# A change to a kernel

A Trainium2 kernel in raw Bass. Each change is traced through the code before it is run; then its result is given, and at the end why.

## The inputs

From the reference program:

~~~python
D_MODEL = 1024
BATCH = 1
SEQ = 512
DEPTH = 2
HEAD_DIM = 64
FOX_HEADS = 6
DIFF_HEADS = 4
DIFF_QK_DIM = 32
DIFF_V_DIM = 64
DSA_HEADS = 6
DSA_KV_DIM = 64
IDX_HEADS = 4
IDX_DIM = 64
DSA_TOPK = 256
ROPE_THETA = 500000.0
ROPE_FRACTION = 4
Q_BLOCK = 128
NORM_EPS = 1e-6
FFN_HIDDEN = -(-8 * D_MODEL // (3 * 256)) * 256
MIX_WIDTH = FOX_HEADS * HEAD_DIM + DIFF_HEADS * DIFF_V_DIM + DSA_HEADS * HEAD_DIM
SPLIT_SIZES = (
    FOX_HEADS * HEAD_DIM,
    FOX_HEADS * HEAD_DIM,
    FOX_HEADS * HEAD_DIM,
    FOX_HEADS,
    DIFF_HEADS * 2 * DIFF_QK_DIM,
    DIFF_HEADS * 2 * DIFF_QK_DIM,
    DIFF_HEADS * DIFF_V_DIM,
    DSA_HEADS * HEAD_DIM,
    DSA_KV_DIM,
    DSA_KV_DIM,
    IDX_HEADS * IDX_DIM,
    IDX_DIM,
    IDX_HEADS,
)
IN_WIDTH = sum(SPLIT_SIZES)
GRID_W = 64
CTX_LEN = 256
ROPE_THETA_2 = 10000.0
A_HEADS = 8
A_KV_HEADS = 2
A_WINDOW = 128
A_BLOCK = 128
B_HEADS = 8
B_Q_LORA = 384
B_KV_LORA = 256
B_NOPE = 64
B_ROPE = 32
B_V = 64
B_BLOCK = 128
def setup_inputs(seed=0):
    out = dict(first_inputs(seed))
    for name, value in second_inputs(seed + 1).items():
        if name != "x":
            out[name + "_2"] = value
    return out
def setup_inputs(seed=0):
    import zlib
    import numpy as np
    out = dict(_drawn_inputs(seed))
    spreads = {}
    factors = {'attn_norm': 4.018,
     'fox_qn': 8.0,
     'fox_kn': 8.0,
     'diff_qn': 8.0,
     'diff_kn': 8.0,
     'diff_lk1': 4.837,
     'diff_lq2': 2.741,
     'diff_subln': 8.0,
     'dsa_qn': 8.0,
     'dsa_kn': 8.0,
     'ffn_norm': 4.813,
     'ctx_2': 3.185,
     'ada_b_2': 8.0,
     'norm_g_2': 8.0,
     'a_sink_2': 8.0,
     'b_q_norm_g_2': 8.0,
     'b_w_uq_2': 5.306,
     'b_kv_norm_g_2': 8.0,
     'c_rpb_2': 8.0}
    for name, (base, spread) in spreads.items():
        noise = np.random.default_rng([zlib.crc32(name.encode()), seed]).standard_normal(out[name].shape)
        drawn = base * np.exp(spread * noise) if base else spread * noise
        out[name] = __import__('jax').numpy.asarray(drawn.astype(out[name].dtype))
    for name, factor in factors.items():
        out[name] = (out[name] * factor).astype(out[name].dtype)
    return out
~~~

## The kernel

This version passes the check below. Parts that the changes do not touch are left out, as marked.

~~~python
from contextlib import ExitStack
import numpy as np
import concourse.bass as bass
from concourse import mybir
F32 = mybir.dt.float32
F32R = mybir.dt.float32r
ALU = mybir.AluOpType
ACT = mybir.ActivationFunctionType
AX = mybir.AxisListType
ds = bass.ds
P = 128
DM = 1024
# ... lines 13 to 41 left out
ROWS = [("fox_qn", 64), ("fox_kn", 64), ("diff_qn", 32), ("diff_kn", 32), ("dsa_qn", 64), ("dsa_kn", 64),
# ... lines 43 to 114 left out
def build_program(nc, I, consts, out):
    ctx = ExitStack()
    with ctx:
# ... lines 118 to 151 left out
        R = X0 + KD * S * 4
# ... lines 153 to 233 left out
        mask_tables = [at(f"mask_table{i}", [P, 2, 14, 64], F32, R + 7168 * i) for i in range(4)]
# ... lines 235 to 281 left out
        sems = {}
        def semaphore(name):
            sems[name] = ctx.enter_context(nc.semaphore(name))
            return sems[name]
        class Signals:
            pass
        sig = Signals()
        sig.x_loaded = semaphore("x_loaded")
        sig.x_half0 = semaphore("x_half0")
        sig.x_half1 = semaphore("x_half1")
        sig.consts = semaphore("consts")
        sig.pad_done = semaphore("pad_done")
        sig.pad_store = semaphore("pad_store")
        sig.out_stored = semaphore("out_stored")
        sig.out_scaled = semaphore("out_scaled")
        sig.w_high_done = semaphore("w_high_done")
        sig.w_low_done = semaphore("w_low_done")
        sig.w_used = semaphore("w_used")
        sig.bank_done = semaphore("bank_done")
        sig.evac_act = semaphore("evac_act")
        sig.evac_vec = semaphore("evac_vec")
        sig.sq_ready = semaphore("sq_ready")
        sig.sq_added = semaphore("sq_added")
        sig.ctx_copied = semaphore("ctx_copied")
        sig.gate_scaled = semaphore("gate_scaled")
        sig.silu_scaled = semaphore("silu_scaled")
        sig.sum_step = semaphore("sum_step")
        sig.root_ready = semaphore("root_ready")
        sig.inv_ready = semaphore("inv_ready")
        sig.full_ready = semaphore("full_ready")
        sig.part_high = semaphore("part_high")
        sig.part_low = semaphore("part_low")
        sig.ctx_part = semaphore("ctx_part")
        sig.staged_ready = semaphore("staged_ready")
        sig.qk_bank = semaphore("qk_bank")
        sig.qk_ready = semaphore("qk_ready")
        sig.scores_ready = semaphore("scores_ready")
        sig.max_ready = semaphore("max_ready")
        sig.probs_ready = semaphore("probs_ready")
        sig.probs_turned = semaphore("probs_turned")
        sig.turned_ready = semaphore("turned_ready")
        sig.turned_second = semaphore("turned_second")
        sig.sum_inverse = semaphore("sum_inverse")
        sig.o_ready = semaphore("o_ready")
        sig.o_done = semaphore("o_done")
        sig.eps_ready = semaphore("eps_ready")
        sig.parts_squared = semaphore("parts_squared")
        sig.parts_summed = semaphore("parts_summed")
        sig.parts_rooted = semaphore("parts_rooted")
        sig.parts_ready = semaphore("parts_ready")
        sig.gate_signed = semaphore("gate_signed")
        sig.gate_logs = semaphore("gate_logs")
        sig.gate_ready = semaphore("gate_ready")
        sig.gates_summed = semaphore("gates_summed")
        sig.gate_copied = semaphore("gate_copied")
        sig.gate_low = semaphore("gate_low")
        sig.idx_rotated = semaphore("idx_rotated")
        sig.z_store0 = semaphore("z_store0")
        sig.z_store1 = semaphore("z_store1")
        sig.z_load0 = semaphore("z_load0")
        sig.silu_ready = semaphore("silu_ready")
        sig.prod_ready = semaphore("prod_ready")
        sig.bias_load0 = semaphore("bias_load0")
        sig.bias_load1 = semaphore("bias_load1")
        sig.bias_raw0 = semaphore("bias_raw0")
        sig.bias_raw1 = semaphore("bias_raw1")
        sig.bias_masked = semaphore("bias_masked")
        sig.bias_stored = semaphore("bias_stored")
        sig.pool_prep = semaphore("pool_prep")
        sig.mod_ready = semaphore("mod_ready")
        sig.side_landed = semaphore("side_landed")
        sig.ada_landed0 = semaphore("ada_landed0")
        sig.ada_landed1 = semaphore("ada_landed1")
        sig.ada_half = semaphore("ada_half")
        sig.ada_added = semaphore("ada_added")
        sig.ada_done = semaphore("ada_done")
        sig.ada_taken = semaphore("ada_taken")
        sig.cond_ready = semaphore("cond_ready")
        sig.x_turned = semaphore("x_turned")
        sig.w_gated = semaphore("w_gated")
        sig.gate_stored = semaphore("gate_stored")
        sig.gate_landed = semaphore("gate_landed")
        sig.x_copied = semaphore("x_copied")
        sig.idx_staged = semaphore("idx_staged")
        sig.idx_turned = semaphore("idx_turned")
        sig.idx_copied = semaphore("idx_copied")
        sig.idx_scores = semaphore("idx_scores")
        sig.idx_relu = semaphore("idx_relu")
        sig.idx_used = semaphore("idx_used")
        sig.combined = semaphore("combined")
        sig.inverse_wide = semaphore("inverse_wide")
        sig.qk_high = semaphore("qk_high")
        sig.wide_ready = semaphore("wide_ready")
        sig.o_scaled = semaphore("o_scaled")
        sig.fold_ready = semaphore("fold_ready")
        sig.fold_taken = semaphore("fold_taken")
        sig.pair_squared = semaphore("pair_squared")
        sig.pair_summed = semaphore("pair_summed")
        sig.pair_rooted = semaphore("pair_rooted")
        sig.pair_inverse = semaphore("pair_inverse")
        sig.pair_wide = semaphore("pair_wide")
        sig.pair_done = semaphore("pair_done")
        sig.keep_ready = semaphore("keep_ready")
        sig.half_scored = semaphore("half_scored")
        sig.sink_ready = semaphore("sink_ready")
        sig.sink_exp = semaphore("sink_exp")
        sig.rope_staged = semaphore("rope_staged")
        sig.keys_staged = semaphore("keys_staged")
        sig.pair_staged = semaphore("pair_staged")
        names = list(sems)
        landed = [ctx.enter_context(nc.semaphore(f"w_landed{i}")) for i in range(2)]
        vec_chain, act_chain, pool_chain, pe_chain, sp_chain = (
            ctx.enter_context(nc.semaphore(n)) for n in ("vec_steps", "act_steps", "pool_steps", "pe_steps", "sp_steps"))
# ... lines 395 to 423 left out
        def claim(e, bank):
            if bank in bank_free:
                name, value = bank_free[bank]
                e.wait_ge(sems[name], value)
# ... lines 428 to 564 left out
        class Modulation:
# ... lines 566 to 568 left out
            def load(self, e, B, L, g):
                for half, free in enumerate(("ada_half", "ada_added")):
                    e.wait_ge(sems[free], B[free] + g)
                    src = by_k(I["ada_w_2"], 4 * half, 4, slice(512 * g, 512 * g + 512), L)
                    e.dma_start(ada_w[:, 4 * half:4 * half + 4, :], src).then_inc(sems[f"ada_landed{half}"], 16)
            def multiply(self, e, B, g, half, ch):
                e.wait_ge(sems[f"ada_landed{half}"], B[f"ada_landed{half}"] + 16 * (g + 1))
# ... lines 576 to 607 left out
        class Part:
            def __init__(self, c, heads, width, at_, gains, turn):
                self.c, self.heads, self.width, self.at, self.gains, self.turn = c, heads, width, at_, gains, turn
# ... lines 611 to 615 left out
        class InProduct(Product):
# ... lines 617 to 636 left out
            def load(self, e, B, L, i, j):
# ... lines 638 to 642 left out
                dst, at_ = w_raw[j % 2][:, 0:4 * n].rearrange("p (k c) -> p k c", k=4), 0
                for r, (a, b) in enumerate(ranges):
# ... lines 645 to 647 left out
                    e.dma_start(dst[:, :, at_:at_ + b - a], by_k(I["w_in"], 4 * j, 4, slice(a, b), L)).then_inc(landed[j % 2] if last else sig.side_landed, 16)
                    at_ += b - a
# ... lines 650 to 906 left out
        class Evac:
# ... lines 908 to 910 left out
            def need(self, e, B, st, r):
                if r < st.all_banks - 1:
                    e.wait_ge(sig.bank_done, B["bank_done"] + r + 1)
                else:
                    e.wait_ge(sig.w_used, B["piece"] + B.get("odd", 0) + st.pieces + 2)
# ... lines 916 to 985 left out
        class SiluOut(Evac):
# ... lines 987 to 992 left out
            def scalar(self, e, B, L, st, i, ch):
                done = 0
                for n, m, t0, nt in st.order():
                    par = m % 2
                    if t0 == 0:
                        e.wait_ge(sems[f"z_store{par}"], B[f"z_store{par}"] + 16 * (m // 2))
# ... lines 999 to 1001 left out
                    if t0 + nt == st.tokens:
                        e.wait_ge(sig.evac_act, B["evac_act"] + done)
                        e.dma_start(z_dram[:, self.k0 + i * 4 + m, 0:st.tokens], self.buf[:, par, 0:st.tokens]).then_inc(sems[f"z_store{par}"], 16)
# ... lines 1005 to 1372 left out
        def guard(e, B, guards, bank):
            for b, name in guards:
                if b == bank:
                    e.wait_ge(sems[name], B[name])
# ... lines 1377 to 1382 left out
        class WidePairs(Stage):
            ORDER = (("H0", 0), ("T1", 0), ("T1", 1), ("H0", 1), ("T1", 2), ("H1", 0), ("H0", 2), ("H1", 1), ("T0", 0), ("H1", 2), ("T0", 1), ("T0", 2))
            def __init__(self, units, turns, first_turn, prologue, o_all, vector_banks, grid=False, lows=()):
# ... lines 1386 to 1412 left out
                for s in range(-1, N + 1):
                    for event in ([("wide", self.ends[s - 1])] if s - 1 in self.ends else []) + [("turn", i) for i in self.mid.get(s, [])]:
# ... lines 1415 to 1461 left out
            def spare_bank(self, e, B, event):
                if self.spare[event]:
                    name, k = self.spare[event]
                    e.wait_ge(sems[name], B[name] + k)
            def tensor(self, e, B, L, ch):
                def turn(i, bank):
                    _, _, _, src, rows_, n, staged, _ = self.turns[i]
                    if staged:
                        e.wait_ge(sems[staged[0]], B[staged[0]] + staged[1])
# ... lines 1471 to 1551 left out
                for s in range(-1, self.N + 1):
# ... lines 1553 to 1560 left out
                    for i in self.mid.get(s, [])[:self.turned_first(s)]:
# ... lines 1562 to 1567 left out
                    for i in self.mid.get(s, [])[self.turned_first(s):]:
# ... lines 1569 to 1572 left out
            def scalar(self, e, B, L, ch):
# ... lines 1574 to 1625 left out
                def load_bias(p):
                    e.dma_start(bias2[p % 2][:, :, 1:15, :], masked_dram[p]).then_inc(sems[f"bias_load{p % 2}"], 16)
                for i in range(self.prologue):
                    copy_turned(i, i)
                for par in range(2):
                    e.wait_ge(sems[f"z_store{par}"], B[f"z_store{par}"])
# ... lines 1632 to 1636 left out
                for s in range(-1, self.N + 1):
                    if 0 <= s < self.N and self.rest[s]:
                        copy_probs(s)
                    for i in self.mid.get(s, [])[:self.turned_first(s)]:
# ... lines 1641 to 1643 left out
                    for i in self.mid.get(s, [])[self.turned_first(s):]:
# ... lines 1645 to 1665 left out
            def vector(self, e, B, L, ch):
# ... lines 1667 to 1688 left out
                def grid_max(s, m):
                    (u, js), b = self.steps[s], self.base(s)
                    j = js[0]
                    if j == 0 and m == 0 and u:
                        name = f"bias_load{u % 2}"
                        e.wait_ge(sems[name], B[name] + 16 * (u // 2 + u % 2))
# ... lines 1695 to 1747 left out
                        e.wait_ge(sig.o_scaled, B["o_scaled"] + (u if self.grid else u - 1))
                    (w, z), i = self.spread(u), ps[:, 7, 0:x.cols]
                    if self.grid:
                        z = backwards(z)
                        w, i = (y.rearrange("p (r c) -> p r c", c=64) for y in (w, i))
                    e.tensor_tensor(w, i, z, ALU.mult).then_inc(sig.wide_ready, 1)
                if not self.grid:
                    for kv in range(2):
                        key = qkv_a[:, :, 512 + 64 * kv:576 + 64 * kv]
                        e.tensor_copy(key_stage[kv][:].rearrange("p t (c w) -> p t c w", c=2),
                                      bc(key.unsqueeze(2), [P, NA, 2, 64])).then_inc(sig.keys_staged, 1)
                for i in range(self.prologue):
                    low_turned(i, i)
                def grid_iteration(s):
                    if s == self.N:
                        gate_piece(e, {n: B[n] for n in ("gate_landed", "pair")}, 1, gate_row, 3)
                    if s + 1 < self.N:
                        context_max(s + 1)
                    if 0 <= s < self.N:
                        copy_probs(s)
                    if s + 1 < self.N:
                        grid_max(s + 1, 0)
                        grid_max(s + 1, 1)
                    if s in self.ends:
                        invert(self.ends[s])
                    if s - 1 in self.cut_at:
                        p, c = self.cut_at[s - 1]
                        pair_low(e, B, p, c, 2 * (p - 1) + c + 1)
                    if s - 1 in self.ends:
                        gate_wide(self.ends[s - 1])
                if self.grid:
                    for s in range(-1, self.N + 1):
                        grid_iteration(s)
                    return
                for s in range(-1, self.N + 1):
                    if s + 1 < self.N:
                        maxima(s + 1)
                    if s + 1 in self.ends and self.units[self.ends[s + 1]].kind == "window":
                        sink_in(self.ends[s + 1])
                    if 0 <= s < self.N:
                        copy_probs(s)
                    if s - 1 in self.ends:
                        gate_wide(self.ends[s - 1])
                    for i in self.mid.get(s, []):
                        low_turned(i, 7)
                    if s in self.ends:
                        invert(self.ends[s])
                    if self.N - 5 <= s < self.N - 1:
                        low_part(s - self.N + 5)
            def gpsimd(self, e, B, L, ch):
                if not self.grid:
                    e.tensor_copy(kvx[:, :, :, 128:160], bc(k_rope.unsqueeze(2), [P, NA, BH, 32])).then_inc(sig.rope_staged, 1)
                for u, x in enumerate(self.units):
                    e.wait_ge(sig.wide_ready, B["wide_ready"] + u + 1)
                    e.wait_ge(sig.o_done, B["o_done"] + u + 1)
                    e.tensor_tensor(self.o_all[:, x.chunk, x.t0:x.t0 + x.cols], o_raw2[:, 0:x.cols], self.spread(u)[0], ALU.mult).then_inc(sig.o_scaled, 1)
        def pair_highs(p):
            return (q_first[:], k_first[:]) if p == 0 else (q_high[:, p % 2, 0:NT, :], k_high[:, p % 2, :, :])
        def pair_parts(p, c):
            high = pair_highs(p)[c].rearrange("p b c -> p (b c)")
            return (q_c, k_c)[c][:, p, :], high, (qc_low, kc_low)[c][:, p, :]
        def pair_high(e, p, c):
            src, high, _ = pair_parts(p, c)
            e.activation(high, src, ACT.Copy).then_inc(sig.qk_high, 1)
        def pair_low(e, B, p, c, n):
            src, high, low = pair_parts(p, c)
            e.wait_ge(sig.qk_high, B["qk_high"] + n)
            e.tensor_tensor(low, src, high.bitcast(F32), ALU.subtract).then_inc(sig.qk_ready, 1)
        class PairAhead(Stage):
            counts = {"qk_high": 2, "qk_ready": 2}
            aside = joined = True
            def scalar(self, e, B, L, ch):
                e.wait_ge(sig.evac_act, B["evac_act"])
                e.wait_ge(sig.evac_vec, B["evac_vec"])
                for par in range(2):
                    e.wait_ge(sems[f"z_store{par}"], B[f"z_store{par}"])
                for c in range(2):
                    pair_high(e, 0, c)
            def vector(self, e, B, L, ch):
                for c in range(2):
# ... lines 1828 to 1850 stand in the diff
                e.wait_ge(sig.bias_stored, B["bias_stored"] + 16 * self.PAIRS)
        class BiasAhead(Stage):
            counts = {"bias_load0": 16}
            aside = True
            def scalar(self, e, B, L, ch):
                e.dma_start(bias2[0][:, :, 1:15, :], masked_dram[0]).then_inc(sig.bias_load0, 16)
        VEC_ROWS = [("attn_norm", 16), ("ffn_norm", 16), ("norm_g_2", 16), ("final_g_2", 8), ("b_q_norm_g_2", 3),
                    ("b_kv_norm_g_2", 2), ("c_2", 8), ("c_ctx_2", 8), ("ada_b_2", 48)]
        VEC_AT, n = {}, 0
        for name, w in VEC_ROWS:
            VEC_AT[name] = n
            n += w
        FIRST, LOADS = 3 + len(VEC_ROWS), 1 + len(ROWS) + 1
        class Start(Stage):
            counts = {"x_loaded": 16 * FIRST, "x_half0": 16, "x_half1": 16, "consts": 16 * LOADS, "x_turned": 9, "x_copied": 1,
                      "cond_ready": 2, "pool_prep": 2, "pad_store": 16, "pad_done": 16, "w_high_done": 1, "w_low_done": 1, "evac_vec": KD,
                      "eps_ready": 1}
            late = tuple(counts)
            def __init__(self, follow):
                self.follow = follow
            def sync(self, e, B, L, ch):
                first = layers[0][1]
                for half in range(2):
                    src = I["x"][0][:, 512 * half:512 * half + 512].rearrange("(t p) d -> p t d", p=P)
                    e.dma_start(x_rows[:, 0:NT, 512 * half:512 * half + 512], src).then_inc(sems[f"x_half{half}"], 16)
                    first.load(e, B, 0, 0, half)
                e.dma_start(con[:, P:], consts[:, P:]).then_inc(sig.consts, 16)
                for name, w in ROWS:
                    lo, hi = ROW_AT[name]
                    src = bass.AP(I[name].tensor, 0, [[0, P], [w, DEPTH], [1, w]])
                    e.dma_start(rows[:, :, lo:hi], src).then_inc(sig.consts, 16)
                e.dma_start(sink[:], bass.AP(I["a_sink_2"].tensor, 0, [[0, P], [1, 8]])).then_inc(sig.consts, 16)
            def gpsimd(self, e, B, L, ch):
                e.memset(pad_rows[:], 0.0).then_inc(sig.pool_prep, 1)
                e.memset(ones[:], 1.0).then_inc(sig.pool_prep, 1)
                e.wait_ge(sig.pool_prep, B["pool_prep"] + 2)
                e.dma_start(pad_rows[:, 0:15, 48:79], I["c_rpb_2"][0]).then_inc(sig.pad_done, 16)
                e.wait_ge(sig.pad_done, B["pad_done"] + 16)
                e.dma_start(pad_dram, pad_rows[:]).then_inc(sig.pad_store, 16)
                e.wait_ge(sig.pad_store, B["pad_store"] + 16)
            def tensor(self, e, B, L, ch):
                e.wait_ge(sig.x_loaded, B["x_loaded"] + 16 * FIRST)
                e.transpose(ps[:, 0, 0:127], vecs[:], ident[0:127, 0:127]).then_inc(sig.x_turned, 1)
                for k in range(KD):
                    bank = (k + 1) % 8
                    if k % 4 == 0:
                        e.wait_ge(sems[f"x_half{k // 4}"], B[f"x_half{k // 4}"] + 16)
                    if k == 7:
                        e.wait_ge(sig.x_copied, B["x_copied"] + 1)
                    for t in range(NT):
                        mm = e.transpose(ps[:, bank, t * P:(t + 1) * P], x_rows[:, t, k * P:(k + 1) * P], ident)
                    mm.then_inc(sig.x_turned, 1)
                    release(bank, B, ("evac_vec", k + 1))
                claim(e, 3)
                for _ in range(32):
                    e.matmul(ps[:, 3, 0:P], ident, ident, start=True, stop=True)
            def vector(self, e, B, L, ch):
                follow = Base(B)
                follow.add(self.counts)
                e.memset(eps_col[:], EPS).then_inc(sig.eps_ready, 1)
                e.wait_ge(sig.x_turned, B["x_turned"] + 1)
                e.tensor_copy(cols[:], ps[:, 0, 0:127]).then_inc(sig.x_copied, 1)
                for k in range(KD):
                    e.wait_ge(sig.x_turned, B["x_turned"] + k + 2)
                    e.tensor_copy(x_t[:, k, :], ps[:, (k + 1) % 8, :]).then_inc(sig.evac_vec, 1)
                    if k:
                        self.follow.cut_chunk(e, follow, k - 1)
                    if k == 4:
                        cut_low(e, B, 0, 2048)
                self.follow.cut_chunk(e, follow, KD - 1)
                self.follow.cut_piece(e, follow)
                e.wait_ge(sig.consts, B["consts"] + 16 * LOADS)
                for name, scale in (("fox_qn", 0.125), ("dsa_qn", 0.125), ("diff_qn", 32 ** -0.5)):
                    lo, hi = ROW_AT[name]
                    ch.step(e.tensor_scalar(rows[:, :, lo:hi], rows[:, :, lo:hi], scale, None, ALU.mult))
                ch.step(e.tensor_tensor(sub_col[:], cols[:, 125:127], cst("sub_scale"), ALU.mult))
                ch.step(e.tensor_copy(ident_r[:], ident))
                ch.step(e.tensor_copy(band_r[:, 0:P], cst("before")))
                ch.step(e.tensor_copy(band_r[:, P:3 * P], cst("causal")[:, 256:512]))
            def scalar(self, e, B, L, ch):
# ... lines 1931 to 1970 left out
        class CausalPairs(Stage):
# ... lines 1972 to 2023 left out
            def spare_bank(self, e, B, event):
                if self.spare[event]:
                    name, k = self.spare[event]
                    e.wait_ge(sems[name], B[name] + k)
# ... lines 2028 to 2489 left out
                gate_piece(e, B, 3, gate_row, 3)
                cut_low(e, B, 3, 2 * DM)
                for t in range(NT):
                    e.wait_ge(sig.sq_ready, B["sq_ready"] + 2 * t + 1)
                    ch.step(e.tensor_tensor(self.half(t, 0), ps[:, 2 * t, :], final_row[:, 0:512], ALU.mult))
                    e.tensor_scalar(out_base[:, t:t + 1], out_sum[:, 2 * t:2 * t + 1], 1.0 / DM, EPS, ALU.mult, ALU.add).then_inc(sig.sq_added, 1)
                    e.wait_ge(sig.root_ready, B["root_ready"] + t + 1)
                    ch.wait(e)
                    e.reciprocal(out_inv[:, t:t + 1], out_inv[:, t:t + 1]).then_inc(sig.inv_ready, 1)
                    e.wait_ge(sig.inv_ready, B["inv_ready"] + t + 1)
                    e.scalar_tensor_tensor(out=self.half(t, 1), in0=ps[:, 2 * t + 1, :], scalar=out_inv[:, t:t + 1],
                                           in1=final_row[:, 512:1024], op0=ALU.mult, op1=ALU.mult).then_inc(sig.x_copied, 1)
            def tensor(self, e, B, L, ch):
                for bank in range(2 * NT):
                    t, h = bank // 2, bank % 2
                    if bank == 6:
                        e.wait_ge(sig.o_done, B["o_done"])
                    if bank == 7:
                        e.wait_ge(sig.wide_ready, B["wide_ready"])
                    for c in range(4):
                        e.matmul(ps[:, bank, c * P:(c + 1) * P], x_t[:, 4 * h + c, t * P:(t + 1) * P], ident, start=c == 0, stop=False, is_transpose=True)
                for j in range(self.pieces):
                    need_piece(e, B, j)
                    wh = w_high[j % 2][:].rearrange("p (k c) -> p k c", k=2)
                    wl = w_low[j % 2][:].rearrange("p (k c) -> p k c", k=2)
                    last = j == self.pieces - 1
                    for bank in range(2 * NT):
                        t, h = bank // 2, bank % 2
                        half, tokens = slice(512 * h, 512 * h + 512), slice(t * P, (t + 1) * P)
                        for kk in range(2):
                            k = 2 * j + kk
                            if bank == 0:
                                e.wait_ge(sig.part_low, B["part_low"] - KD + k + 1)
                            mm = three(e, ps[:, bank, :], wh[:, kk, half], wl[:, kk, half],
                                       self.hi[:, k, tokens], self.lo[:, k, tokens], "h", False, last and kk == 1)
                        if last:
                            mm.then_inc(sig.x_turned, 1)
                    if not last:
                        mm.then_inc(sig.w_used, 1)
        def by_k(w, k0, nk, cols_, l=None):
            w = w if l is None else w[ds(l, 1)].rearrange("a k c -> (a k) c")
            return w[k0 * P:(k0 + nk) * P, cols_].rearrange("(k p) c -> p k c", p=P)
        def down_rows(L, k, nk):
            w = I["w_down"][ds(L, 1), ds(k * P, nk * P), :]
            return w.rearrange("a (k p) c -> p (a k) c", p=P)
        def vcol(name):
            return lambda L, k: cols[:, ds(L * KD + (VEC_AT[name] + k), 1)]
        def causal_tiles(mask):
            return [(t, list(range(t + 1)), mask(t)) for t in range(NT)]
        gains = [(Gained(L, "attn_norm", gated, 2048, L == 0), Gained(L, "ffn_norm", ffn_squares, 2048)) for L in range(DEPTH)]
        context = ContextIn()
        mod_norms = [ModNorm(0, 6, (7, 0), context), ModNorm(1, 0, (1, 2))]
        def layer_one(L):
            attention, ffn = gains[L]
            last = L == DEPTH - 1
            return [
                attention, InProduct(h1_hi, h1_lo, attention), CausalPairs(),
                Split(o_all1, o1_hi, o1_lo, first=3, cut=2 * DM),
                WideProduct(lambda L, k, nk: by_k(I["w_out"], k, nk, slice(0, DM), L), [2] * 4, Parts(o1_early_hi, o1_hi),
                            Parts(o1_early_lo, o1_lo), AddOut(follow=ffn), paced=KD, early=1, guards=((6, "o_done"), (7, "wide_ready"))),
                ffn, GateUp(h1_hi, h1_lo, GatedOut(), ffn),
                (WideProduct if last else MaskingProduct)(down_rows, [1] * 2 + [2] * 10, act_hi, act_lo, AddOut(follow=mod_norms[0] if last else gains[L + 1][0]), paced=KF),
            ]
        layers = [layer_one(L) for L in range(DEPTH)]
        for stages in layers:
            stages[1].first_bank, stages[-1].first_bank = (1 if stages is layers[0] else 2), 2
        layers[-1][-1].guest = context
        def from_in(mode, c0, width, evac, w="ab_in_w_2", kind=Product, **kw):
            return kind(mode, lambda L, g, k0, nk: by_k(I[w][0], k0, nk, ds(g * width + c0, width)), kw.pop("groups", 1), [4, 4],
                           width, h2_hi, h2_lo, evac, **kw)
        pad_windows = bass.AP(pad_dram.tensor, 0, [[2048, CH], [1, 64], [128, 16], [1, 64]])
        def bias_source(h, half):
            return pad_windows[ds(h, 1), :, 1 - half:15 - half, :].rearrange("h u r c -> (h u) r c")
        def window_mla_units():
            units, turns, first_turn, lows = [], [], [], []
            here = [(t, max(0, t - 1), min(NT - 1, t + 1) - max(0, t - 1) + 1,
                     band_r[:, (P if t == 0 else 0):(2 * P if t == NT - 1 else 3 * P)]) for t in range(NT)]
            whole = [(t, 0, NT, None) for t in range(NT)]
            there = [(NT + t, 0, 0, None) for t in range(NC)]
            def keys_of(kv):
# ... lines 2570 to 2580 stand in the diff
                q = lambda m, b, p=p: q_high[64 * m:64 * m + 64, p % 2, b, :]
                k = lambda m, a, b, p=p: k_high[64 * m:64 * m + 64, p // 2, a:b, :]
                q_low = lambda m, b, p=p: window_q_low[64 * m:64 * m + 64, p % 2, b, :]
                k_low = lambda m, a, b, p=p: window_k_low[p // 2][64 * m:64 * m + 64, a:b, :]
                value = lambda m, kt, p=p: qkv_a[:, kt, 640 + 64 * (p // 2):704 + 64 * (p // 2)]
                units.append(WideUnit("window", p, 2 * p, p, 0, here, q, k, value, q_low, k_low))
                units.append(WideUnit("window", p, 2 * p, p, S, there, q, k, value, q_low, k_low))
            beside = [qkv_r[:, :, a:a + 256].rearrange("p b (m c) -> p m b c", m=2) for a in (0, 256)]
            for p in range(BH // 2):
# ... lines 2590 to 2596 stand in the diff
                        turns.append((at_.pop(0), 4 + p, dst[0:96, m, 0:4, :], lambda x, h=2 * p + m, src=src: src(h, x), 96, 4, staged, ""))
                        lows.append(low[m][0:96, 0:4, :])
                    turns.append((at_.pop(0), 4 + p, dst[0:96, :, 4:6, :], lambda x, p=p, src=src: src(2 * p + x // 2, 4 + x % 2), 96, 4, staged, "two"))
                    lows.append([low[m][0:96, 4:6, :] for m in range(2)])
                first_turn.append(len(turns))
                q = lambda m, b, qs=qs: qs[0:96, m, b, :]
                k = lambda m, a, b, ks=ks: ks[0:96, m, a:b, :]
                q_low = lambda m, b, q_lows=q_lows: q_lows[m][0:96, b, :]
                k_low = lambda m, a, b, k_lows=k_lows: k_lows[m][0:96, a:b, :]
                value = lambda m, kt, p=p: kvx[:, kt, 2 * p + m, 0:64]
                units.append(WideUnit("mla", 4 + p, 2 * p, 4 + p, 0, whole, q, k, value, q_low, k_low))
                units.append(WideUnit("mla", 4 + p, 2 * p, 4 + p, S, there, q, k, value, q_low, k_low))
            return (units, turns, first_turn, 6), lows
        def grid_units():
            units, first_turn = [], []
            whole = [(t, 0, NT, None) for t in range(NT)]
            for p in range(CH // 2):
                first_turn.append(2 * p)
                qs, ks = pair_highs(p)
                q = lambda m, b, qs=qs: qs[64 * m:64 * m + 64, b, :]
                k = lambda m, a, b, ks=ks: ks[64 * m:64 * m + 64, a:b, :]
                q_low = lambda m, b, p=p: qc_low[64 * m:64 * m + 64, p, b * P:b * P + P]
                k_low = lambda m, a, b, p=p: kc_low[64 * m:64 * m + 64, p, a * P:b * P].rearrange("p (b c) -> p b c", c=P)
                value = lambda m, kt, p=p: v_c[:, kt, (2 * p + m) * 64:(2 * p + m) * 64 + 64]
                units.append(WideUnit("grid", p, 2 * p, p, 0, whole, q, k, value, q_low, k_low))
            return units, [], first_turn, 0
        pairs_, lows = window_mla_units()
        window_mla = WidePairs(*pairs_, o_all2, {"window": 1, "mla": 2}, lows=lows)
        grid = WidePairs(*grid_units(), o_all3, {"grid": 1}, grid=True)
        block_two = [
            context, ModGain(),
            mod_norms[0],
            from_in("tok", QA, 512, CopyOut(lambda i, m, t0: qkv_a[:, m, 0:512], HD ** -0.5), tokens=ALL, paced=KD),
            KeysIn("tok", None, 1, [4, 4], 288, h2_hi, h2_lo, CopyOut(lambda i, m, t0: qkv_a[:, m, 512:800]), tokens=ALL, joined=True),
            Rotary2([(qkv_a[:, 0:NT, a:a + 320].rearrange("p t (h d m) -> p t h d m", h=5, m=2), 5, 32, "a") for a in (0, 320)] +
                    [(k_rope[:, 0:NT, :].rearrange("p t (h d m) -> p t h d m", h=1, m=2), 1, 16, "b")], rope_a),
            from_in("feat", CQ, 512, LatentOut(0), kind=LatentsIn, tokens=ALL, joined=True),
            from_in("feat", CQ + 512, 128, LatentOut(4), kind=LatentsIn, tokens=ALL, joined=True),
            from_in("feat", ZA, 512, SiluOut(0, z_out), tokens=ALL, joined=True),
            from_in("feat", ZB, 512, SiluOut(4, z_out), tokens=ALL, joined=True),
            QueriesUp("tok", lambda L, g, k0, nk: by_k(I["b_w_uq_2"][0], k0, nk, ds(g * 384, 384)), 2, [3], 384, lat_hi, lat_lo,
                    InvertedOut(0, lambda i, m, t0: q_b[:, m, i * 384:(i + 1) * 384]), tokens=ALL, paced=3, joined=True),
            Rotary2([(q_b[:, 0:NT, :].rearrange("p t (h w) -> p t h w", h=BH)[:, :, :, 64:96].rearrange("p t h (d m) -> p t h d m", m=2),
                      BH, 16, "b")], rope_b),
            Product("tok", lambda L, g, k0, nk: by_k(I["b_w_ukv_2"][0], k0, nk, ds(g * 512, 512)), 2, [2], 512, lat_hi, lat_lo,
                    InvertedOut(1, lambda i, m, t0: kvx[:, m, 4 * i:4 * i + 4, 0:128].rearrange("p h (s d) -> p h s d", s=2)[:, :, ::-1, :],
                            view=lambda a: a.rearrange("p (h s d) -> p h s d", h=4, s=2)), tokens=ALL, k_at=3, joined=True),
            window_mla,
            Split(o_all2, o2_hi, o2_lo, first=4),
            Product("feat", lambda L, g, k0, nk: by_k(I["ab_out_w_2"][0], k0, nk, ds(g * 512, 512)), 2, [4, 4], 512, o2_hi, Parts(o2_early_lo, o2_lo),
                    AddOut(0, follow=mod_norms[1]), tokens=ALL, paced=KD),
            GateOut(),
            mod_norms[1],
            from_in("feat", 3 * DM, 512, SiluOut(0, zc_out), w="c_in_w_2", groups=2, paced=KD),
            BiasAhead(), GateIn(),
            from_in("feat", 0, 512, CopyOut(lambda i, m, t0: q_c[:, i * 4 + m, :].rearrange("p (r c) -> p r c", c=64), HD ** -0.5, view=backwards),
                    w="c_in_w_2", groups=2, joined=True),
            from_in("feat", DM, 512, CopyOut(lambda i, m, t0: k_c[:, i * 4 + m, t0:(S if t0 == 0 else ALL)]), w="c_in_w_2", groups=2, tokens=ALL, joined=True),
            PairAhead(),
            from_in("tok", 2 * DM, 512, CopyOut(lambda i, m, t0: v_c[:, m, ds(i * 512, 512)]), w="c_in_w_2", groups=2, tokens=ALL, joined=True),
            grid,
            Split(o_all3, oc_hi, oc_lo, reverse=True),
            RowsProduct(lambda L, k, nk: by_k(I["c_out_w_2"][0], k, nk, slice(0, DM)), oc_hi, oc_lo),
        ]
        block_two[block_two.index(window_mla) + 2].held = True
        block_two[block_two.index(window_mla) + 2].guards = ((6, "o_done"), (7, "wide_ready"))
        for a, b in zip(block_two, block_two[1:]):
            if isinstance(a, ModNorm):
                b.first_bank, b.early = (1, 3)[a.l], 1
                b.warm = 14
            if isinstance(b, QueriesUp):
                b.warm = 9
        start = Start(gains[0][0])
        products = [s for stages in layers + [block_two] for s in stages if isinstance(s, Product)]
        for a, b in zip(products, products[1:]):
            a.next_size = b.first_size
            if b.joined:
                b.first_bank = (a.first_bank + a.groups * a.all_banks) % a.ring
        products[-1].next_size = 0
        products[-2].gates_next = True
        STREAM = ("piece", "pair", "w_high_done", "w_low_done", "w_used")
        def enter(e, B, before, but=()):
            for n in sorted({n for s in before for n, v in s.counts.items() if v and n not in STREAM + but}):
                e.wait_ge(sems[n], B[n])
        def run(e, engine, ch, barrier=True):
            for n in SIGNALS[engine]:
                e.sem_inc(sems[n], HEAD_START if n in PIPELINED else 1)
# ... lines 2684 to 2718 left out
        SIGNALS = {
            "sync": ["consts", "x_half0", "x_half1", "side_landed", "ada_landed0", "ada_landed1", "out_stored", "gate_stored", "gate_landed"],
            "scalar": ["x_loaded", "out_scaled", "turned_second", "o_done", "sq_ready", "root_ready", "part_high", "qk_ready", "qk_high", "probs_ready", "parts_squared", "parts_rooted", "gate_logs", "gate_copied", "z_store0",
                       "z_store1", "silu_ready", "cond_ready", "idx_copied", "idx_relu", "evac_act", "ctx_part", "ctx_copied", "wide_ready", "fold_ready", "pair_rooted", "sink_exp", "bias_raw0", "bias_raw1", "bias_stored"],
# ... lines 2723 to 2726 left out
            "gpsimd": ["sq_added", "silu_scaled", "staged_ready", "bias_masked", "pool_prep", "o_scaled", "pair_squared", "pair_staged", "rope_staged", "fold_taken"],
# ... lines 2728 to 2766 left out
~~~

## The check

Each version is built for the chip and then run in the instruction-level simulator with its race detector on. The run must end, and the outputs must be finite and agree with the reference within bounds. A version can fail by a data race, a semaphore race, a deadlock, NaN or inf, wrong values, a read of memory that it has not written, or a refusal by the build. The simulator fills memory that was never written with NaN and refuses most reads of bytes that still belong to an earlier tile. The race detector takes semaphore waits and drains, with what follows from them, as order. Queue order serves between TensorE's matmuls and transposes, except in the row-tile case below; on another engine it does not order a compute instruction's write after an earlier compute instruction's read, whatever the distance. It also counts as data races, when nothing orders them, two engines on one PSUM bank and 32-partition quadrant, reads included; two matmuls from different row tiles of one tiling mode into one bank and quadrant; and two Pool instructions in which different Q7 cores both read or both write the same 16 partitions, the cores being counted from each operand's start partition. A wait on an engine's compute instruction covers its earlier compute instructions. Most reads of SBUF or PSUM bytes last written under another tensor's name are refused, padding included.

## Change 1, to the kernel above

~~~diff
--- before.py
+++ after.py
@@ -1828,23 +1828,26 @@
                     pair_low(e, B, 0, c, c + 1)
         class MaskedBias:
             PAIRS = CH // 2
-            LOADS, STORES = {2: (0, 1), 3: (2, 3), 6: (4, 5), 7: (6, 7)}, {4: (0, 1), 5: (2, 3), 8: (4, 5), 9: (6, 7)}
             counts = {"bias_raw0": 32 * PAIRS, "bias_raw1": 32 * PAIRS, "bias_masked": PAIRS, "bias_stored": 16 * PAIRS}
             def beside(self, e, B, j):
-                for n in self.LOADS.get(j, ()):
+                n = j - 2
+                if 0 <= n < self.PAIRS:
+                    if n >= 2:
+                        e.wait_ge(sig.bias_masked, B["bias_masked"] + n - 1)
                     if n >= 4:
-                        e.wait_ge(sig.bias_stored, B["bias_stored"] + 64)
+                        e.wait_ge(sig.bias_stored, B["bias_stored"] + 16 * (n - 3))
                     for m in range(2):
                         for half in range(2):
-                            e.dma_start(mask_tables[n % 4][64 * half:64 * half + 64, m, :, :], bias_source(2 * n + m, half)).then_inc(sems[f"bias_raw{n // 2 % 2}"], 16)
-                for n in self.STORES.get(j, ()):
+                            e.dma_start(mask_tables[n % 4][64 * half:64 * half + 64, m, :, :], bias_source(2 * n + m, half)).then_inc(sems[f"bias_raw{n % 2}"], 16)
+                n = j - 4
+                if 0 <= n < self.PAIRS:
                     e.wait_ge(sig.bias_masked, B["bias_masked"] + n + 1)
                     e.dma_start(masked_dram[n], mask_tables[n % 4][:]).then_inc(sig.bias_stored, 16)
             def mask(self, e, B):
                 mask = cst("colmask").unsqueeze(1).unsqueeze(1).to_broadcast([P, 2, 14, 64])
                 for n in range(self.PAIRS):
-                    name = f"bias_raw{n // 2 % 2}"
-                    e.wait_ge(sems[name], B[name] + 128 * (n // 4 + 1))
+                    name = f"bias_raw{n % 2}"
+                    e.wait_ge(sems[name], B[name] + 64 * (n // 2 + 1))
                     table = mask_tables[n % 4][:]
                     e.tensor_tensor(table, table, mask, ALU.add).then_inc(sig.bias_masked, 1)
             def stored(self, e, B):
@@ -2570,11 +2573,12 @@
                 for a, b in ((0, 4), (4, 6)):
                     turns.append((0, 0, k_high[:, kv, a:b, :], lambda x, a=a: key_stage[kv][:, a + x, :], P, b - a, ("keys_staged", kv + 1), ""))
                     lows.append(window_k_low[kv][:, a:b, :])
-            keys_of(0)
             for p in range(4):
                 for c, (a, b) in enumerate(((0, 4), (4, 6))):
                     turns.append((5 * p - 3 + c, p, q_high[:, p % 2, a:b, :], lambda x, p=p, a=a: qkv_a[:, a + x, P * p:P * p + P], P, b - a, None, ""))
                     lows.append(window_q_low[:, p % 2, a:b, :])
+                if p == 0:
+                    keys_of(0)
                 first_turn.append(len(turns))
                 if p == 0:
                     keys_of(1)
@@ -2590,7 +2594,7 @@
                 qs, ks = beside if p % 2 == 0 else (q_high, k_high)
                 q_lows = [latent_q_low[:, 0], latent_q_low[:, 1]] if p % 2 == 0 else [odd_q_low[:], qkv_r[:, :, 512:640]]
                 k_lows = [latent_k_low[:, 0], latent_k_low[:, 1]]
-                at_ = [20 + 5 * p + c for c in (-6, -5, -4, -3, -3, -2)]
+                at_ = [20 + 5 * p + c for c in (-4, -4, -3, -3, -2, -2)]
                 for dst, low, staged, src in ((qs, q_lows, None, lambda h, b: q_b[:, b, 96 * h:96 * h + 96]),
                                          (ks, k_lows, ("rope_staged", 1), lambda h, b: kvx[:, b, h, 64:160])):
                     for m in range(2):
~~~

### Trace

1. The diff, hunk by hunk.
- Hunk 1, `MaskedBias`: the `LOADS`/`STORES` tables give way to `n = j - 2` for loads and `n = j - 4` for stores, one pair per piece. A new wait on `bias_masked` is added. The `bias_stored` wait goes from a flat `+ 64` to `+ 16 * (n - 3)`. The raw semaphore goes from `n // 2 % 2` to `n % 2`, and `mask` now waits for `64 * (n // 2 + 1)`. Buffers: `mask_tables[n % 4]`, `pad_dram`, `masked_dram`.
- Hunk 2, `window_mla_units`: `keys_of(0)` moves behind the two query turns of p = 0. It touches the order of `turns` and `lows`.
- Hunk 3: the steps of the six MLA turns become -4, -4, -3, -3, -2, -2 relative to 20 + 5p, from -6, -5, -4, -3, -3, -2.

2. Number of pairs and pieces. The old tables name pairs 0 to 7, so `PAIRS` is 8. `MaskingProduct` has pieces `[1] * 2 + [2] * 10`, which is 12, numbered 0 to 11. The loads fall at j = 2 to 9 and the stores at j = 4 to 11, where the old last store was at 9. If `beside` is called for every piece, j = 11 exists and all eight stores are issued. The call site is left out, so that part stays open. `stored` waits for 16 * 8 = 128, which eight stores give.

3. Raw semaphores: can a `mask` wait be met by another pair's loads? Each pair issues four DMAs of 16, hence 64. `bias_raw0` takes pairs 0, 2, 4, 6, in total 256, equal to `32 * PAIRS`; `bias_raw1` likewise. `mask` for n = 0 waits for 64. Pair 2 posts on the same semaphore, but its load at j = 4 first executes `e.wait_ge(sig.bias_masked, B["bias_masked"] + n - 1)`, here + 1, so pair 0 has been masked and its wait has passed. For n = 4 the wait is + 3: pairs 0 to 2 are masked, and pair 2's wait for 128 has passed. For n = 7 it is + 6: pairs 0 to 5 are masked, and pair 5's wait for 192 on `bias_raw1` has passed. The four DMAs of a single pair share the semaphore, but the wait asks for their full sum. This half closes on the new `bias_masked` wait.

4. Can the new wait block for ever? Load 2 needs pair 0 masked, which needs only load 0, issued at j = 2. Load 7 at j = 9 needs pairs 0 to 5 masked, and load 5 was issued at j = 7. Store n at j = n + 4 needs pair n masked, and its load was issued at j = n + 2. Within these lines every wait points backwards, so there is no cycle among them.

5. Reuse of the four tables. Load 4 writes `mask_tables[0]`, which store 0 reads. Load 5 overwrites table 1 after store 1, and load 7 table 3 after store 3. The guard is `e.wait_ge(sig.bias_stored, B["bias_stored"] + 16 * (n - 3))`: 16 for n = 4, 32 for n = 5, 48 for n = 6, 64 for n = 7. As a count of earlier stores that is right. The question is whether the count identifies those stores.

6. The stores in flight at the waits before loads 4, 5 and 7, in the order of one queue:
- j = 4: load 2, then store 0.
- j = 5: load 3, then store 1.
- j = 6: load 4 waits for `bias_stored` + 16. Stores 0 and 1 have both been issued, each with `.then_inc(sig.bias_stored, 16)`. Then store 2 follows.
- j = 7: load 5 waits for + 32, with stores 0, 1 and 2 issued.
- j = 9: load 7 waits for + 64, with stores 0 to 4 issued.

Does anything make store 1 wait for store 0? The store is preceded only by `e.wait_ge(sig.bias_masked, B["bias_masked"] + n + 1)`, which tells that the table is masked and nothing about an earlier store. Load 3's wait at j = 5 is also on `bias_masked`. No wait on `bias_stored` precedes the one for load 4. So stores 0 and 1 can be in flight together, posting to one semaphore.

7. Does queue order rescue it? The stores go out on one engine's queue. The Trainium skill's page "DMA: Bandwidth & Descriptors" states that completion is not FIFO per issuing engine, that each participating DMA engine posts its own +1, and that a wait for the earlier DMA's count can pass on early increments of the later DMA when both share a semaphore. With stores 0 and 1 in flight, some increments from store 1 can stand in for missing ones of store 0, and the value 16 is reached while part of store 0 is still reading `mask_tables[0]`. Load 4 then overwrites bytes not yet stored. The wait can be met by different increments, and the same holds at 32 with store 2 in flight.

8. How the old form differs. Its wait was `B["bias_stored"] + 64` before loads 4 to 7. Stores 0 to 3 went out at j = 4 and 5, and stores 4 to 7 only at j = 8 and 9, behind that wait on the same issuer. So 64 was the sum of everything issued and could be met in one way only. The change to a rolling count drops that property while keeping a single `bias_stored`.

9. Does `bias_masked` + 3, waited on just before load 4, order store 0? `mask` increments it after the `tensor_tensor` on each table and waits only for `bias_raw` semaphores. It never waits for `bias_stored`, and the loads 0 to 2 that + 3 rests on were issued before store 0, so nothing about store 0 follows. The finding stands.

10. Hunk 2. Before: keys of 0 (2 turns), queries of 0 (2), `first_turn` 4, keys of 1 (2), prologue 6. After: queries (2), keys of 0 (2), `first_turn` 4, keys of 1 (2), still 6. `lows` is appended beside each turn, so the indices still agree. The key turns carry `("keys_staged", kv + 1)`, and `vector` performs both key stagings before `low_turned`; a query turn placed first does not wait for the stagings, and they wait for no turn in the printed lines. No fault shows.

11. Hunk 3. For p = 0 the steps are 16, 16, 17, 17, 18, 18; for p = 1, 21 to 23; for p = 2, 26 to 28. `q_high`/`k_high` taken over by odd p = 1 finish window use by step 19, before 21. The `beside` buffers of p = 0 finish at step 24, before 26. The later start only widens these gaps, and the last turn remains at -2. The six pops match six entries. Two turns in one step already occurred at -3. The allocation of spare banks is left out, so no verdict on banks rests on it.

12. Weighing. The riskiest part that closes is the raw semaphore by parity, closed by the `bias_masked` wait. The part that does not close is the `bias_stored` wait before loads 4 to 7: from j = 6 on, several unordered stores feed one semaphore and an intermediate value is awaited. It is present on every pass through that code; the overwrite of a table still being stored is its consequence on unlucky timing. The missing lines on `beside` calls and spare banks are lesser risks. The forecast is a semaphore race on `bias_stored`, first at the wait before load 4.

Verdict before the run: it fails with a semaphore race (chance of passing: 8 in 100).

### Result

The version failed with a semaphore race.

~~~text
SemaphoreRace: Activation (I-1526) waits for semaphore $160 bias_stored >= 17, which can be met by Activation (I-1510) (incremented it to 17) and also by Activation (I-1520) (incremented it to 33): on hardware the wait may pass after either.
~~~

## Trying a fix

Step 6 found it. The 17 is the load 4 wait's 16 above a starting 1; I-1510 is store 0, reaching 17, and I-1520 store 1, reaching 33. Each store must follow its predecessor's completion, which mends the waits before loads 5 to 7 too.

~~~diff
--- before.py
+++ after.py
@@ -1843,4 +1843,6 @@
                 if 0 <= n < self.PAIRS:
                     e.wait_ge(sig.bias_masked, B["bias_masked"] + n + 1)
+                    if n:
+                        e.wait_ge(sig.bias_stored, B["bias_stored"] + 16 * n)
                     e.dma_start(masked_dram[n], mask_tables[n % 4][:]).then_inc(sig.bias_stored, 16)
             def mask(self, e, B):
~~~

Store n now starts after the full count of stores 0 to n - 1, so every increment beyond an awaited value is ordered after those it counts. The totals stay at 16 per store, and each new wait asks only for stores already issued, so it adds no cycle. The left-out calls of beside, the end at piece 11 and the moved MLA turns could still hide a second fault, which the early race message would have covered. Chance of passing: 77 in 100.

The patched version passed the check.

The pass confirms that the race on `bias_stored` is gone and that the stores complete. It proves neither the moved turns nor any other hunk alone, and the patched version was not run on a chip. The patch cures the fault but adds more order than needed: stores 5 to 7 come after the last load wait, and `stored` asks for the whole sum. It gives up overlap between stores; no other place needs mending.

## Why change 1 failed

A wait for at least a count is safe only when each increment it leaves uncounted that can stand in for a counted one is ordered after the wait or after the increments it counts. The message applies that rule; the old flat wait met it, since it covered every store issued before it. On a chip the result could be wrong: by the page that step 7 names, load 4 could overwrite `mask_tables[0]` under store 0.

The trace in hindsight. The forecast was right. Steps 6 and 7 decided it, with step 9 ruling out `bias_masked` as the missing order. Step 8 names what protected the old form. Step 2 left the `beside` calls open because the call site is left out; the patched version shows that the later stores suffice for this check. Step 11's finishing steps 19 and 24 and its spare banks rested on left-out lines; the patched version keeps that reordering, so the check accepts it. No second fault showed.

To carry over. For each wait for at least a count, list the increments that it leaves uncounted. Each that can stand in for a counted one must be ordered after the wait or after the increments that the wait counts; an awaited value equal to the whole sum of what has been issued is one way to meet this, and a wait between the DMAs is another.
